# Modulated layer: convolution and attention mixer, then top-4-of-32 expert feed-forward

A Trainium2 kernel in raw Bass, and a series of changes to it. Each change is traced through the code, then its result is given.

The kernel gives each engine its own program in one block and orders them only by semaphores. SP streams weights by DMA into regions of one SBUF arena, the tensor engine multiplies and transposes into eight PSUM banks, and ACT and DVE move the results back to SBUF. The front part computes a convolution branch and an attention branch, mixes them into `x1`, and transposes `x1` for the router. The expert part works on pairs of 64-row blocks: a one-hot matmul gathers rows into banks 7 and 6, `gate_up` fills banks 4 and 5, `act_transpose` uses bank 7, `down` uses bank 6, and `scatter` adds into banks 0 to 3. On SP and the tensor engine, pairs 0 to 14 are unrolled and the remaining ones run in a `Fori` loop up to `n_pairs`; ACT's loop starts at pair 1.

## The inputs

The reference program's inputs, by name, type and shape:

~~~text
x: float32 [1, 256, 1024]
c: float32 [1, 1024]
w_ada: float32 [1, 1024, 6144]
b_ada: float32 [1, 6144]
norm_mix_g: float32 [1, 1024]
w_in: float32 [1, 1024, 5120]
b_in: float32 [1, 5120]
hy_conv_w: float32 [1, 3, 1536]
hy_conv_b: float32 [1, 1536]
filt_w1: float32 [1, 17, 64]
filt_b1: float32 [1, 64]
filt_w2: float32 [1, 64, 64]
filt_b2: float32 [1, 64]
filt_w3: float32 [1, 64, 64]
filt_b3: float32 [1, 64]
filt_w4: float32 [1, 64, 1024]
filt_freq: float32 [1, 64]
hy_d_skip: float32 [1, 512]
lambda_qk: float32 [1, 4, 64]
attn_subln_g: float32 [1, 128]
w_hy_out: float32 [1, 512, 1024]
w_attn_out: float32 [1, 512, 1024]
w_mix_out: float32 [1, 1024, 1024]
norm_ffn_g: float32 [1, 1024]
w_router: float32 [1, 1024, 32]
b_router: float32 [1, 32]
w_gate_up: float32 [1, 32, 1024, 2048]
b_gate_up: float32 [1, 32, 2048]
w_down: float32 [1, 32, 1024, 1024]
b_down: float32 [1, 32, 1024]
final_norm_g: float32 [1024]
~~~

## The kernel

This version passes the check below. Parts that the changes do not touch are left out, as marked.

~~~python
import math
from contextlib import ExitStack
import concourse.bass as bass
from concourse import mybir
F32 = mybir.dt.float32
I32 = mybir.dt.int32
U32 = mybir.dt.uint32
ALU = mybir.AluOpType
ACT = mybir.ActivationFunctionType
AX = mybir.AxisListType
P = 128
D = 1024
L = 256
TT = L // P
KD = D // P
HW = 512
CT = HW // P
HEADS = 4
E = 32
TOPK = 4
FE = 1024
SLOTS = 64
ITEMS = 48
EXTRA = ITEMS - E
EPS = 1e-5
LAM_INIT = 0.2
SLOPES = [2.0 ** (-8.0 * (h + 1) / HEADS) for h in range(HEADS)]
TWO_PI = 2.0 * math.pi
TAB = {}
# ... lines 30 to 34 left out
TABW = _at
# ... lines 36 to 70 left out
def build(nc, a, out):
    with ExitStack() as ctx:
        regions = {}
        top = [0]
        def region(name, words):
            regions[name] = (top[0], words)
            top[0] += words
# ... lines 78 to 85 left out
        arena = ctx.enter_context(nc.sbuf_tensor("arena", [P, top[0]], F32))
        table_i = ctx.enter_context(nc.sbuf_tensor("table_i", [1, 64], I32))
        ps = ctx.enter_context(nc.psum_tensor("ps", [P, 8, 512], F32))
        def at(name, off=0, words=None):
            o, w = regions[name]
            words = w - off if words is None else words
            assert off + words <= w, name
            return arena[:, o + off:o + off + words]
        def tab(name):
            o, w = TAB[name]
            return at("tab", o, w)
        def span(name, off, words):
            o = regions[name][0] + off
            return arena[:, o:o + words]
# ... lines 100 to 102 left out
        NJ, NC = 4, 2
# ... lines 104 to 109 left out
        Y = at("ur", 0, 2048).rearrange("p (f c) -> p f c", f=4)
# ... lines 111 to 147 left out
        def tiny(words):
            o = tiny_at[0]
            tiny_at[0] += words
            return at("tiny", o, words)
# ... lines 152 to 164 left out
        M = tiny(64).rearrange("p (t e) -> p t e", t=TT)
        G = tiny(64).rearrange("p (t e) -> p t e", t=TT)
# ... lines 167 to 177 left out
        GT = at("at", 0, 256)
        hTp = at("ht", 0, 1024).rearrange("p (k s) -> p k s", k=KD)
        Sel = at("ht", 1024, 256).rearrange("p (t s) -> p t s", t=TT)
        Wt = at("ht", 1280, 256).rearrange("p (t s) -> p t s", t=TT)
        Wtmp = at("ht", 1536, 256).rearrange("p (t s) -> p t s", t=TT)
        Pw = at("ht", 1792, 256).rearrange("p (t q) -> p t q", t=TT)
        actT = at("sc", 512, 512).rearrange("p (j s) -> p j s", j=4)
        act_o = at("sc", 0, 512)
        u_sb, s_sb, t_sb, g_sb = at("kt", 0, 512), at("kt", 512, 512), at("ve", 0, 512), at("ve", 512, 512)
        mask = at("cs", 0, 128).rearrange("p (i s) -> p i s", i=2)
        fin = at("xn").rearrange("p (t d) -> p t d", t=TT)
        zT = at("sc", 0, 256)
        w1, w2, w3 = at("sc", 256, 64), at("sc", 320, 64), at("sc", 384, 64)
        hid = at("qm", 0, 256)
        ang, turns = at("kt", 0, 256), at("kt", 256, 256)
        C_C, C_BHY, C_BQ, C_BK, C_BG, C_W, C_CB, C_DS, C_SG, C_F = 0, 8, 20, 24, 28, 44, 80, 92, 96, 97
        def col(c, p0=0, p1=P):
            return prmT[p0:p1, c:c + 1]
        def sem(name):
            return ctx.enter_context(nc.semaphore(name))
        names = """tab_in x_in prm_in filt_in decay_in dft_in inv_in ada_in lam_in bv_in br_in wr_in gain_in
            gub_in bd_in fg_in out_done res_ps bd_sb
            prm_zero qm_zero pad_zero prmT_ps prmT_sb sig_c silu_c
            f1_ps f2_ps f3_ps f4_ps ang_1 ang_2 ang_3 hid_1 hid_2 hid_3 filt_sb
            weighted x_sq xn_rdy xT_ps ada_used ada0_sb ada1_sb ada2_sb mc_ps
            mc_sb h1_sb h1_act kA_ps kN_ps kB_ps kA_sb kf_done
            u_ps u_sb v_sb vT_rdy vt_ps vt_sb V_ps Y_rdy yT_ps yhy_rdy lam_a lam_e
            s_ps s_sb negm_rdy exp_done a_rdy aT_ps aT_sb o_ps o_sq on_rdy oT_ps oT_sb
            rb_ps rb_sb pj_ps pj_sb gat_rdy mix_ps x1_rdy x2_rdy x1_sq rs_rdy xs_rdy x1T_ps bc_sb x1T_dve x1T_act exc_sb ga0_sb
            log_ps top_rdy top_exp m_rdy rank_ps cnt_ps cnt_sb ex_ps g_all gt_ps gt_sb tables sel0_rdy
            consumed tr_done sc_done ga_done pt_done
            g_rdy sig_rdy act_rdy actT_rdy y_rdy ga_sb pt_sb sel_rdy wt_rdy mask_rdy
            sc_tile fin_sq fin_rdy dve_step act_step dve_loop pool_step""".split()
        S = {n: sem(n) for n in names}
        s_front = [sem(f"front_in{j}") for j in range(6)]
        s_slot = [sem(f"slot_in{k}") for k in range(10)]
        s_last = [sem(f"last_down_in{c}") for c in range(4)]
        pj_bank = (0, 1, 4, 5)
        class Steps:
            def __init__(self, eng, s, base=0):
                self.eng, self.s, self.base, self.n = eng, s, base, 0
            def __call__(self, ins):
                ins.then_inc(self.s, 1)
                self.n += 1
                self.eng.wait_ge(self.s, self.base + self.n)
            def start(self, ins):
                ins.then_inc(self.s, 1)
                self.n += 1
        def sig(eng, ins, name, value):
            ins.then_inc(S[name], 1)
            eng.wait_ge(S[name], value)
# ... lines 229 to 249 left out
        def block_view(b):
            kind = b[0]
            k = {"ada": 2, "in": 8, "hy": 4, "att": 4, "mix": 4}[kind]
            return ring[where[b] % 6].rearrange("p (k n) -> p k n", k=k)
# ... lines 254 to 257 left out
        NS = len(slots)
        A0, DA, B0, DB, PAIR = 0, NJ, NJ + NC, 2 * NJ + NC, 2 * (NJ + NC)
        FIXED = E // 2 - 1
        fixed_slot = [(PAIR * FIXED + i) % NS for i in range(DB)]
        uses_before = [sum(n % NS == k for n in range(PAIR * FIXED)) for k in range(NS)]
        def place(p, i):
            if isinstance(p, int):
                n = PAIR * p + i
                return slots[n % NS], s_slot[n % NS], 16 * (n // NS + 1)
            k = fixed_slot[i]
            return slots[k], s_slot[k], p * 16 + 16 * (uses_before[k] + 1 - FIXED)
        def piece(c):
            return slots[fixed_slot[DA + c // 2]][:, 2048 * (c % 2):2048 * (c % 2 + 1)]
        def used(p, i):
            return p * PAIR + i
# ... lines 273 to 276 left out
        def _(sp):
            def wait_used(b):
# ... lines 279 to 283 left out
                elif kind == "mix":
                    sp.wait_ge(S["mix_ps"], 1 if i == 0 else 5)
                else:
                    sp.wait_ge(S["pj_ps"], KD)
            sp.dma_start(at("tab"), a["t_small"]).then_inc(S["tab_in"], 16)
            sp.wait_ge(S["prm_zero"], 1)
# ... lines 290 to 306 left out
            def gate_up(place_, expert, j):
                dst, landed, _ = place_
                src = w_gu[expert, j] if isinstance(expert, int) else w_gu[bass.ds(expert, 1), j]\
                    .rearrange("o p n -> p (o n)")
                sp.dma_start(dst, src).then_inc(landed, 16)
            def down(place_, expert, c):
                dst, landed, _ = place_
                src = w_dn[expert, c] if isinstance(expert, int) else w_dn[bass.ds(expert, 1), c]\
                    .rearrange("o p n -> p (o n)")
                sp.dma_start(dst, src).then_inc(landed, 16)
# ... lines 317 to 324 left out
            down(place(0, DA), 0, 0)
            sp.wait_ge(S["pj_sb"], KD)
            down(place(0, DA + 1), 0, 1)
            sp.dma_start(b_down[0:E, :], a["b_down"][0]).then_inc(S["bd_in"], 16)
# ... lines 329 to 332 left out
            gate_up(place(0, B0 + 2), 1, 2)
            sp.wait_ge(S["x1_rdy"], 5)
            sp.wait_ge(S["bc_sb"], 4)
            gate_up(place(0, B0 + 3), 1, 3)
            def free(p, i):
                sp.wait_ge(S["consumed"], used(p, i - NS + 1))
# ... lines 339 to 360 left out
            def expert_of(index):
                return sp.value_load(table_i[0:1, bass.ds(index, 1)], min_val=0, max_val=E - 1)
# ... lines 363 to 365 left out
            for p in range(1, FIXED):
                pair_of(p, 2 * p, 2 * p + 1)
            sp.wait_ge(S["tables"], 2)
            n_pairs = sp.value_load(table_i[0:1, 48:49], min_val=E // 2, max_val=ITEMS // 2)
            with sp.Fori(FIXED, n_pairs) as p:
# ... lines 371 to 381 left out
        def _(pool):
            nc.gpsimd.memset(prm, 0.0).then_inc(S["prm_zero"], 1)
            pool.wait_ge(S["filt_sb"], TT)
            nc.gpsimd.memset(at("qm"), 0.0).then_inc(S["qm_zero"], 1)
            pool.wait_ge(S["kB_ps"], 2)
            nc.gpsimd.memset(uraw[:, :, 0:1], 0.0).then_inc(S["pad_zero"], 1)
            nc.gpsimd.memset(uraw[:, :, 257:258], 0.0).then_inc(S["pad_zero"], 1)
        @block.tensor
        def _(pe):
            mm = pe.matmul
            def bank(b, n=512, o=0):
                return ps[:, b, o:o + n]
            def front_in(b):
                n = where[b]
                pe.wait_ge(s_front[n % 6], 16 * (n // 6 + 1))
                return block_view(b)
            pe.wait_ge(S["tab_in"], 16)
            pe.wait_ge(S["prm_in"], 16 * 11)
            pe.transpose(bank(3, 128), prm, ident).then_inc(S["prmT_ps"], 1)
            pe.wait_ge(S["filt_in"], 16 * 5)
            mm(ps[0:64, 0, 0:256], w1[0:17, :], zT[0:17, :], start=True, stop=True).then_inc(S["f1_ps"], 1)
            pe.wait_ge(S["hid_1"], 1)
            mm(ps[0:64, 1, 0:256], w2[0:64, :], hid[0:64, :], start=True, stop=True).then_inc(S["f2_ps"], 1)
            pe.wait_ge(S["hid_2"], 1)
            mm(ps[0:64, 2, 0:256], w3[0:64, :], hid[0:64, :], start=True, stop=True).then_inc(S["f3_ps"], 1)
            def ada_first(b, js):
                for j in js:
# ... lines 409 to 415 left out
            def ada_pair(g, b, pair):
                pe.wait_ge(S["weighted"], 2 * (g - 1) + pair + 1)
                w = block_view(("ada", g, 2 * pair))
                for q in range(4):
                    last = mm(ps[32 * q:32 * q + 32, b, :], ones[:, 0:32], w[:, 0, q * 512:(q + 1) * 512],
                              start=(pair == 0), stop=(pair == 1))
                last.then_inc(S["ada_used"], 2)
            def ada_cols(g, b):
                for j in range(4):
                    last = pe.transpose(bank(b, 128, j * 128), adr[g][:, j * P:(j + 1) * P], ident)
                return last
            def rows_turned(ks):
                for k in ks:
                    for t in range(TT):
                        last = pe.transpose(bank(k // 2, 128, (k % 2) * 256 + t * 128), xn[:, t, k * P:(k + 1) * P],
                                            ident)
                return last
# ... lines 433 to 436 left out
            for s in range(2):
                for t in range(TT):
                    mm(bank(4 + 2 * s + t), hid[0:64, t * P:(t + 1) * P], w4[0:64, s * HW:(s + 1) * HW],
                       start=True, stop=True).then_inc(S["f4_ps"], 1)
            ada_first(3, (1,))
            pe.wait_ge(S["xn_rdy"], 1)
# ... lines 443 to 446 left out
            def spectrum(b, f0, taps):
                for t in range(TT):
                    last = mm(bank(b), dft[:, t, f0:f0 + P], taps[:, t, :], start=(t == 0), stop=(t == TT - 1))
                return last
# ... lines 451 to 524 left out
            def weights_T(j):
                pe.wait_ge(S["a_rdy"], j + 1)
                if j >= 2:
                    pe.wait_ge(S["aT_sb"], j - 1)
                for k in range(TT):
                    last = pe.transpose(bank(3, 128, (j % 2) * 256 + k * 128), ab[j % 2][:, k * P:(k + 1) * P], ident)
                last.then_inc(S["aT_ps"], 1)
# ... lines 532 to 549 left out
            for k in range(KD):
                last = mm(bank(1, E), modc[:, 1, 2 + k // 4, k % 4:k % 4 + 1].to_broadcast([P, P]), wr[:, k, :],
                          start=(k == 0), stop=(k == KD - 1))
            last.then_inc(S["rb_ps"], 1)
            def attention_gate(i):
                m = i // 2
                if i % 2 == 0:
                    if m == 1:
                        pe.wait_ge(S["rb_sb"], 1)
                    elif m == 3:
                        pe.wait_ge(S["u_sb"], 15)
# ... lines 561 to 579 left out
            def heads_turned(t):
                pe.wait_ge(S["on_rdy"], t + 1)
                for h in range(HEADS):
                    last = pe.transpose(bank(3, 128, h * 128), on[:, h * P:(h + 1) * P], ident)
                last.then_inc(S["oT_ps"], 1)
            def project(i, src, w, o):
                for k in range(CT):
                    last = mm(bank(pj_bank[i % 4], 256, o), w[:, k, i * P:(i + 1) * P], src[:, k, :],
                              start=(k == 0), stop=(k == CT - 1))
                return last
            pe.wait_ge(S["aT_sb"], 2 * HEADS)
            heads_turned(0)
            pe.wait_ge(S["u_sb"], 18)
            for i in range(3):
                project(i, y_hyT, why, 0)
            pe.wait_ge(S["oT_sb"], 1)
            heads_turned(1)
            project(3, y_hyT, why, 0)
            pe.wait_ge(S["oT_sb"], TT)
            for i in range(KD):
                if i >= 4:
                    pe.wait_ge(S["pj_sb"], i - 3)
                    project(i, y_hyT, why, 0)
                project(i, y_atT, wat, 256).then_inc(S["pj_ps"], 1)
            mix = [front_in(("mix", i, 0)) for i in range(2)]
            def mixed(t, c0, n, k):
                return mm(bank(7 if c0 == 768 else 2 * t + c0 // 512, n), merged[:, k, t * P:(t + 1) * P],
                          mix[k // 4][:, k % 4, c0:c0 + n], start=(k == 0), stop=(k == KD - 1), skip_group_check=True)
            pe.wait_ge(S["pj_sb"], 6)
            for k in range(4):
                mixed(0, 0, 512, k)
                mixed(0, 512, 512, k)
                mixed(1, 0, 512, k)
                mixed(1, 512, 256, k)
                last = mixed(1, 768, 256, k)
            last.then_inc(S["mix_ps"], 1)
            for k in range(4, KD):
                if k >= 6:
                    pe.wait_ge(S["pj_sb"], k + 1)
                for h in range(2):
                    last = mixed(0, 512 * h, 512, k)
            last.then_inc(S["mix_ps"], 1)
            for k in range(4, KD):
                last = mixed(1, 0, 512, k)
            last.then_inc(S["mix_ps"], 1)
            turned_bank = ((4, 5), (6, 5))
            def residual_turned(t, ks):
                for k in ks:
                    last = pe.transpose(bank(turned_bank[t][k // 4], 128, (k % 4) * 128), x1[:, t, k * P:(k + 1) * P], ident)
                return last
            def router(t, ks):
                for k in ks:
                    last = mm(bank(4, E, 256 + E * t), hT[:, k, t * P:(t + 1) * P], wr_scaled[:, k, :],
                              start=(k == 0), stop=(k == KD - 1))
                return last
            pe.wait_ge(S["x1_rdy"], 2)
            residual_turned(0, range(KD)).then_inc(S["x1T_ps"], 1)
            for k in range(4, KD):
                last = mixed(1, 512, 256, k)
            last.then_inc(S["mix_ps"], 1)
            pe.wait_ge(S["x1_rdy"], 3)
            residual_turned(1, range(4)).then_inc(S["x1T_ps"], 1)
            for k in range(4, KD):
                last = mixed(1, 768, 256, k)
            last.then_inc(S["mix_ps"], 1)
            pe.wait_ge(S["rb_sb"], 2)
            pe.wait_ge(S["x1T_dve"], 1)
            pe.wait_ge(S["x1T_act"], 1)
            router(0, range(KD))
            pe.wait_ge(S["x1_rdy"], 5)
            residual_turned(1, range(4, KD)).then_inc(S["x1T_ps"], 1)
            pe.wait_ge(S["x1T_dve"], 2)
            pe.wait_ge(S["x1T_act"], 2)
            router(1, range(KD)).then_inc(S["log_ps"], 1)
            for t in range(TT):
                for h in range(2):
                    last = mm(bank(2 * t + h), ident, x1[:, t, h * 512:(h + 1) * 512],
                              start=True, stop=False, skip_group_check=True)
                last.then_inc(S["res_ps"], 1)
            pe.wait_ge(S["m_rdy"], 1)
            mm(bank(5, 32, 128), tri, M[:, 0, :], start=True, stop=True)
            mm(bank(5, 32, 160), ones, M[:, 0, :], start=True, stop=False)
            mm(bank(5, 32, 160), tri, M[:, 1, :], start=False, stop=True).then_inc(S["rank_ps"], 1)
            mm(bank(4, 32, 0), ones, M[:, 0, :], start=True, stop=False)
            mm(bank(4, 32, 0), ones, M[:, 1, :], start=False, stop=True)
            for t in range(TT):
                last = mm(ps[0:32, 4, 128:256], M[:, t, :], ones, start=(t == 0), stop=(t == TT - 1))
            last.then_inc(S["cnt_ps"], 1)
            def gather(p):
                pe.wait_ge(S["sel_rdy"], p + 1)
                for half in range(2):
                    b = 7 - half
                    for kk in range(4):
                        k = 4 * half + kk
                        for t in range(TT):
                            last = mm(bank(b, 128, kk * 128), xn[:, t, k * P:(k + 1) * P], Sel[:, t, :],
                                      start=(t == 0), stop=(t == TT - 1))
                    last.then_inc(S["ga_done"], 1)
            def gate_up(p, s):
                for h in range(2):
                    for b in range(2):
                        mm(ps[64 * h:64 * h + 64, 4 + b, :], mask[E * b:E * b + E, s, :],
                           sel_bias[E * b:E * b + E, h * 512:(h + 1) * 512], start=True, stop=False)
                first = B0 if s else A0
                for j in range(NJ):
                    w, landed, count = place(p, first + j)
                    pe.wait_ge(landed, count)
                    for kk in range(2):
                        k = 2 * j + kk
                        for b in range(2):
                            for h in range(2):
                                o = kk * 2048 + b * 1024 + h * 512
                                last = mm(ps[64 * h:64 * h + 64, 4 + b, :], hTp[:, k, s * 64:(s + 1) * 64],
                                          w[:, o:o + 512], start=False, stop=(k == KD - 1))
                    last.then_inc(S["consumed"], 1)
            def act_transpose():
                for j in range(4):
                    last = pe.transpose(bank(7, 128, j * 128), act_o[:, j * P:(j + 1) * P], ident)
                last.then_inc(S["tr_done"], 1)
            def down(pieces):
                n = KD // len(pieces)
                for c, (rows, landed, count) in enumerate(pieces):
                    pe.wait_ge(landed, count)
                    for qq in range(n):
                        q = n * c + qq
                        lhs = actT[:, q % 4, (q // 4) * 64:(q // 4) * 64 + 64]
                        for h in range(2):
                            last = mm(ps[64 * h:64 * h + 64, 6, :], lhs,
                                      rows[:, qq * D + h * 512:qq * D + (h + 1) * 512],
                                      start=(q == 0), stop=(q == 7))
                    if q % 4 == 3:
                        last.then_inc(S["consumed"], 1)
            def scatter(stop):
                for t in range(TT):
                    for h in range(2):
                        last = mm(bank(2 * t + h), Pw[:, t, :], y[:, h * 512:(h + 1) * 512],
                                  start=False, stop=stop, skip_group_check=True)
                    if stop and t < TT - 1:
                        last.then_inc(S["sc_tile"], 1)
                last.then_inc(S["sc_done"], 1)
            def place_weights():
                for t in range(TT):
                    last = pe.transpose(bank(7, 128, t * 128), Wt[:, t, :], ident)
                last.then_inc(S["pt_done"], 1)
            pe.wait_ge(S["gub_in"], 32)
            pe.wait_ge(S["sel0_rdy"], 1)
            pe.wait_ge(S["xs_rdy"], 1)
            for k in range(KD):
                mm(bank(7 - k // 4, 128, (k % 4) * 128), xn[:, 0, k * P:(k + 1) * P], Sel[:, 0, :],
                   start=(k % 4 == 0), stop=False, skip_group_check=True)
            pe.wait_ge(S["sel_rdy"], 1)
            pe.wait_ge(S["xs_rdy"], TT)
            for k in range(KD):
                last = mm(bank(7 - k // 4, 128, (k % 4) * 128), xn[:, 1, k * P:(k + 1) * P], Sel[:, 1, :],
                          start=False, stop=True, skip_group_check=True)
                if k % 4 == 3:
                    last.then_inc(S["ga_done"], 1)
            pe.wait_ge(S["cnt_sb"], 2)
            pe.wait_ge(S["ga0_sb"], 1)
            pe.wait_ge(S["ga_sb"], 1)
            mm(bank(6, 48, 384), cntT2[0:E, :], tri[0:E, 0:48], start=True, stop=True).then_inc(S["ex_ps"], 1)
            pe.wait_ge(S["mask_rdy"], 1)
            gate_up(0, 0)
            pe.wait_ge(S["exc_sb"], 1)
            pe.wait_ge(S["g_all"], TOPK)
            for t in range(TT):
                last = pe.transpose(ps[0:32, 6, 128 * t:128 + 128 * t], G[:, t, :], ident)
            last.then_inc(S["gt_ps"], 1)
            pe.wait_ge(S["gt_sb"], 1)
            pe.wait_ge(S["bd_sb"], 1)
            for t in range(TT):
                for h in range(2):
                    mm(bank(2 * t + h), GT[0:E, t * P:(t + 1) * P], b_down[0:E, h * 512:(h + 1) * 512],
                       start=False, stop=False, skip_group_check=True)
            def down_a(p):
                pe.wait_ge(S["act_rdy"], p * 2 + 1)
                act_transpose()
                pe.wait_ge(S["actT_rdy"], p * 2 + 1)
                down([place(p, DA + c) for c in range(NC)])
            def gate_up_b(p):
                gate_up(p, 1)
                pe.wait_ge(S["y_rdy"], p * 2 + 1)
                gather(p + 1)
            def down_b(p):
                pe.wait_ge(S["ga_sb"], p * 2 + 2)
                pe.wait_ge(S["act_rdy"], p * 2 + 2)
                act_transpose()
                pe.wait_ge(S["actT_rdy"], p * 2 + 2)
                pe.wait_ge(S["wt_rdy"], p + 1)
                place_weights()
                pe.wait_ge(S["ga_sb"], p * 2 + 3)
                if isinstance(p, int):
                    down([place(p, DB + c) for c in range(NC)])
                else:
                    down([(piece(c), s_last[c], p * 16 + 16 * (1 - FIXED)) for c in range(4)])
            down_a(0)
            gate_up_b(0)
            down_b(0)
            def pair_of(p):
                pe.wait_ge(S["mask_rdy"], p + 1)
                gate_up(p, 0)
                pe.wait_ge(S["y_rdy"], p * 2)
                pe.wait_ge(S["pt_sb"], p)
                scatter(False)
                down_a(p)
                gate_up_b(p)
                down_b(p)
            for p in range(1, FIXED):
                pair_of(p)
            pe.wait_ge(S["tables"], 2)
            n_pairs = pe.value_load(table_i[0:1, 48:49], min_val=E // 2, max_val=ITEMS // 2)
            with pe.Fori(FIXED, n_pairs) as p:
                pair_of(p)
            pe.wait_ge(S["y_rdy"], n_pairs * 2)
            pe.wait_ge(S["pt_sb"], n_pairs)
            scatter(True)
        @block.scalar
        def _(act):
            A = nc.scalar.activation
# ... lines 799 to 812 left out
            def bias_rows(g):
                for q in range(4):
                    o = g * 2048 + q * 512
                    act.dma_start(adr[g][32 * q:32 * q + 32, :], a["b_ada"][0, o:o + 512].partition_broadcast(32))\
                        .then_inc(S["ada_in"], 16)
            act.wait_ge(S["prmT_sb"], 1)
            sig(act, A(at("cs", 0, 8), prmT[:, C_C:C_C + 8], ACT.Sigmoid), "sig_c", 1)
            def sine(n):
                act.wait_ge(S[f"ang_{n}"], 1)
                A(hid[0:64, :], ang[0:64, :], ACT.Sin).then_inc(S[f"hid_{n}"], 1)
# ... lines 823 to 825 left out
            for t in range(TT):
                A(xn[:, t, :], x[:, t, :], ACT.Square, accum_out=ss[:, t:t + 1]).then_inc(S["x_sq"], 1)
            bias_rows(1)
            bias_rows(2)
# ... lines 830 to 868 left out
            for t in range(TT):
                act.wait_ge(S["vt_ps"], t + 1)
                A(vtc[:, t, :], ps[:, 3 + t, :], ACT.Copy).then_inc(S["vt_sb"], 1)
            for n in range(12, 16):
                evacuate(n)
            def every_partition(dst, g, q):
                for r in range(4):
                    last = A(dst[32 * r:32 * r + 32, :], adr[g][32 * q:32 * q + 32, :], ACT.Copy)
                last.then_inc(S["bc_sb"], 1)
            act.wait_ge(S["ada1_sb"], 1)
            every_partition(gate1B[:, 0:512], 1, 0)
            every_partition(gate1B[:, 512:1024], 1, 1)
            for j in range(2 * HEADS):
# ... lines 882 to 897 left out
                if j in (4, 7):
                    t = j // 4 - (j == 4)
                    act.wait_ge(S["o_ps"], 4 if j == 4 else 8)
                    if t:
                        act.wait_ge(S["on_rdy"], t)
                    A(at("bv"), ps[:, 6 + t, :], ACT.Square).then_inc(S["o_sq"], 1)
            for n, g in enumerate((at("uc", 2048, 1024), at("ur", 2048, 1024))):
                act.wait_ge(S["u_sb"], 16 + 2 * n)
                A(g, g, ACT.Sigmoid).then_inc(S["gat_rdy"], 1)
            act.wait_ge(S["s_ps"], 2 * HEADS)
            act.wait_ge(S["o_ps"], 2 * HEADS)
            act.wait_ge(S["ada2_sb"], 2)
            for h in range(2):
                every_partition(gate2B[:, 512 * h:512 * (h + 1)], 2, 2 + h)
            def row_squares(t, h, ready):
                act.wait_ge(S["x1_rdy"], ready)
                A(at("ve" if t else "kt", 512 * h, 512), x1[:, t, 512 * h:512 * (h + 1)], ACT.Square,
                  accum_out=ss4[:, 2 * t + h:2 * t + h + 1]).then_inc(S["x1_sq"], 1)
            def rows_over_norm(t):
                act.wait_ge(S["rs_rdy"], 1)
                act.wait_ge(S["res_ps"], t + 1)
                A(xn[:, t, :], x1[:, t, :], ACT.Copy, scale=rs[:, t:t + 1]).then_inc(S["xs_rdy"], 1)
            def columns_in(t, half):
                act.wait_ge(S["x1T_ps"], 1 + t + half * t)
                A(hT[:, 4 * half:4 * half + 4, t * P:(t + 1) * P],
                  ps[:, 5, :].rearrange("p (k t) -> p k t", k=4), ACT.Copy).then_inc(S["x1T_act"], 1)
            row_squares(0, 0, 1)
            row_squares(0, 1, 2)
            columns_in(0, 1)
            row_squares(1, 0, 3)
            row_squares(1, 1, 5)
            columns_in(1, 1)
            rows_over_norm(0)
            rows_over_norm(1)
            act.wait_ge(S["top_rdy"], 1)
            A(gexp, gexp, ACT.Exp).then_inc(S["top_exp"], 1)
            def sigmoid(i):
                act.wait_ge(S["g_rdy"], i + 1)
                A(s_sb, g_sb, ACT.Sigmoid, scale=1.702).then_inc(S["sig_rdy"], 1)
            def act_copy(i):
                act.wait_ge(S["tr_done"], i + 1)
                A(actT.rearrange("p j s -> p (j s)"), ps[:, 7, :], ACT.Copy).then_inc(S["actT_rdy"], 1)
            def gathered_half(p, half):
                act.wait_ge(S["ga_done"], p * 2 + (half + 1))
                for kk in range(4):
                    k = 4 * half + kk
                    last = A(hTp[:, k, :], ps[:, 7 - half, kk * P:(kk + 1) * P], ACT.Identity,
                             scale=gs2(k), bias=sh2(k))
                last.then_inc(S["ga_sb"], 1)
            gathered_half(0, 1)
            act.wait_ge(S["gt_ps"], 1)
            A(GT[0:E, :], ps[0:E, 6, 0:256], ACT.Copy).then_inc(S["gt_sb"], 1)
            def gathered(p):
                for half in range(2):
                    gathered_half(p, half)
            def pair_of(p):
                sigmoid(p * 2)
                act_copy(p * 2)
                sigmoid(p * 2 + 1)
                gathered(p + 1)
                act_copy(p * 2 + 1)
            pair_of(0)
            act.wait_ge(S["tables"], 2)
            n_pairs = act.value_load(table_i[0:1, 48:49], min_val=E // 2, max_val=ITEMS // 2)
            with act.Fori(1, n_pairs) as p:
# ... lines 963 to 972 left out
        def _(v):
            V = nc.vector
# ... lines 975 to 1021 left out
            step(V.tensor_scalar(xn[:, 0, :], x[:, 0, :], rs[:, 0:1], None, ALU.mult))
            V.tensor_scalar(xn[:, 1, :], x[:, 1, :], rs[:, 1:2], None, ALU.mult).then_inc(S["xn_rdy"], 1)
            v.wait_ge(S["f4_ps"], 4)
            v.wait_ge(S["decay_in"], 16)
# ... lines 1026 to 1039 left out
            def ada_columns(g, b):
                v.wait_ge(S["mc_ps"], g + 1)
                src = ps[:, b, :].rearrange("p (j q r) -> p q j r", j=4, q=4)[:, :, :, 0]
                sig(v, V.tensor_copy(modc[:, g, :, :], src), "mc_sb", g + 1)
            def modulated(shift, scale):
                for k in range(KD // 2):
                    last = V.tensor_scalar(hT[:, k, :], ps[:, k // 2, (k % 2) * 256:(k % 2) * 256 + 256],
                                           scale(k), shift(k), ALU.mult, ALU.add)
                return last
# ... lines 1049 to 1091 left out
            for t in range(TT):
                v.wait_ge(S["u_ps"], 11 + t)
                V.tensor_tensor(ve[:, t, :], ps[:, (10 + t) % 3, :], at("bv"), ALU.add).then_inc(S["v_sb"], 1)
            ada_rows(2, 7, 0)
            v.wait_ge(S["V_ps"], 4)
# ... lines 1097 to 1113 left out
            gs_cols = at("modc", 32, KD).unsqueeze(2).to_broadcast([P, KD, E])
            v.wait_ge(S["rb_ps"], 1)
            v.wait_ge(S["br_in"], 16)
            sig(v, V.tensor_tensor(at("br"), at("br"), ps[:, 1, 0:E], ALU.add), "rb_sb", 1)
# ... lines 1118 to 1141 left out
            def turned(j):
                v.wait_ge(S["aT_ps"], j + 1)
                if j >= 2:
                    v.wait_ge(S["o_ps"], j - 1)
                V.tensor_copy(aT[j % 2].rearrange("p k q -> p (k q)"), ps[:, 3, (j % 2) * 256:(j % 2) * 256 + 256])\
                    .then_inc(S["aT_sb"], 1)
# ... lines 1148 to 1156 left out
            def head_turned(t):
                v.wait_ge(S["oT_ps"], t + 1)
                V.tensor_scalar(y_atT[:, :, t * P:(t + 1) * P], ps[:, 3, :].rearrange("p (h q) -> p h q", h=HEADS),
                                col(C_SG), 1.0 - LAM_INIT, ALU.mult, ALU.mult).then_inc(S["oT_sb"], 1)
# ... lines 1161 to 1170 left out
            head_turned(1)
            mt = at("ab")
            for i in range(KD):
                v.wait_ge(S["pj_ps"], i + 1)
                v.wait_ge(S["gat_rdy"], i // 4 + 1)
                b = ps[:, pj_bank[i % 4], :]
                step(V.tensor_tensor(mt[:, 0:256], b[:, 0:256], gate_hy[:, i, :], ALU.mult))
                step(V.tensor_tensor(mt[:, 256:512], b[:, 256:512], gate_at[i], ALU.mult))
                sig(v, V.tensor_tensor(merged[:, i, :], mt[:, 0:256], mt[:, 256:512], ALU.add), "pj_sb", i + 1)
            v.wait_ge(S["bc_sb"], 2)
            def residual(t, c0, n, ready, count):
                v.wait_ge(S["mix_ps"], ready)
                b = 7 if c0 == 768 else 2 * t + c0 // 512
                step(V.tensor_tensor(flat[0][:, 0:n], ps[:, b, 0:n], gate1B[:, c0:c0 + n], ALU.mult))
                sig(v, V.tensor_tensor(x1[:, t, c0:c0 + n], x[:, t, c0:c0 + n], flat[0][:, 0:n], ALU.add), "x1_rdy", count)
            def columns_in(t, ready):
                v.wait_ge(S["x1T_ps"], ready)
                V.tensor_copy(hT[:, 0:4, t * P:(t + 1) * P], ps[:, 4 + 2 * t, :].rearrange("p (k t) -> p k t", k=4))\
                    .then_inc(S["x1T_dve"], 1)
            residual(0, 0, 512, 2, 1)
            residual(0, 512, 512, 2, 2)
            residual(1, 0, 512, 3, 3)
            columns_in(0, 1)
            residual(1, 512, 256, 4, 4)
            residual(1, 768, 256, 5, 5)
            columns_in(1, 2)
            v.wait_ge(S["x1_sq"], 4)
            step(V.tensor_tensor(ss, ss4.rearrange("p (t h) -> p t h", t=TT)[:, :, 0],
                                 ss4.rearrange("p (t h) -> p t h", t=TT)[:, :, 1], ALU.add))
            rstd(rs, ss, D, S["rs_rdy"])
            v.wait_ge(S["log_ps"], 1)
            v.wait_ge(S["rs_rdy"], 1)
            for t in range(TT):
                step(V.scalar_tensor_tensor(log[:, t, :], ps[:, 4, 256 + E * t:256 + E * t + E], rs[:, t:t + 1], at("br"),
# ... lines 1205 to 1210 left out
            step(V.tensor_tensor(oh, iota[:, 0:E].unsqueeze(1).unsqueeze(1).to_broadcast([P, TOPK, TT, E]),
                                 which.unsqueeze(3).to_broadcast([P, TOPK, TT, E]), ALU.is_equal))
            sig(v, V.tensor_reduce(M, oh.rearrange("p k t e -> p t e k"), AX.X, ALU.add), "m_rdy", 1)
            topv = top8[:, :, 0:TOPK].rearrange("p t k -> p k t")
            sig(v, V.tensor_tensor(gexp, topv, topv[:, 0, :].unsqueeze(1).to_broadcast([P, TOPK, TT]), ALU.subtract),
                "top_rdy", 1)
            v.wait_ge(S["rank_ps"], 1)
            step(V.tensor_copy(rank, ps[:, 5, 128:192].rearrange("p (t e) -> p t e", t=TT)))
            for t in range(TT):
                for e in range(2):
                    last = V.tensor_scalar(Sel[:, t, e * SLOTS:(e + 1) * SLOTS], iota[:, 0:SLOTS],
                                           rank[:, t, e:e + 1], M[:, t, e:e + 1], ALU.is_equal, ALU.mult)
                    if e == 0:
                        step.start(last)
                    else:
                        v.wait_ge(S["dve_step"], step.n)
                        last.then_inc(S["sel_rdy" if t else "sel0_rdy"], 1)
            def rows_of(p):
                src = ohI[:, bass.ds(p * 2, 2)] if not isinstance(p, int) else ohI[:, 2 * p:2 * p + 2]
                V.tensor_copy(mask, src.unsqueeze(2).to_broadcast([P, 2, SLOTS])).then_inc(S["mask_rdy"], 1)
            rows_of(0)
            def blocks_beyond(dst, cnt, tmp, signal=None):
                step(V.tensor_scalar(dst, cnt, 64.0, None, ALU.is_gt))
                for n, edge in enumerate((128.0, 192.0)):
                    step(V.tensor_scalar(tmp, cnt, edge, None, ALU.is_gt))
                    ins = V.tensor_tensor(dst, dst, tmp, ALU.add)
                    sig(v, ins, signal, n + 1) if signal else step(ins)
            v.wait_ge(S["cnt_ps"], 1)
            blocks_beyond(cntT2[0:E, :], ps[0:E, 4, 128:256], cntT[0:E, :], "cnt_sb")
            blocks_beyond(nov, ps[:, 4, 0:32], tmpe)
            def positions():
                step(V.tensor_tensor(inc, exc[:, 0:E], nov, ALU.add))
                step(V.tensor_tensor(tmpe, exc[:, 0:E], tab("item")[:, 0:E], ALU.subtract))
                step(V.tensor_scalar(tmpe, tmpe, 31.0, None, ALU.add))
                wide = lambda c: c.unsqueeze(1).to_broadcast([P, TT, E])
                step(V.tensor_scalar(wrk, rank, 64.0, None, ALU.is_ge))
                step(V.tensor_tensor(wrk, wrk, wide(tmpe), ALU.mult))
                step(V.tensor_tensor(wrk, wrk, wide(tab("item")[:, 0:E]), ALU.add))
                step(V.scalar_tensor_tensor(wrk2, wrk, 64.0, rank, ALU.mult, ALU.add))
                for k in range(TOPK):
                    step(V.tensor_tensor(pos_k[:, k, :, :], oh[:, k, :, :], wrk2, ALU.mult))
                step(V.tensor_reduce(pk, pos_k, AX.X, ALU.add))
# ... lines 1253 to 1259 left out
            def select(st):
                for k in range(TOPK):
                    for t in range(TT):
# ... lines 1263 to 1267 left out
                        if k == TOPK - 1 and t == TT - 1:
                            ins.then_inc(S["sel_rdy"], 1)
                        else:
                            st(ins)
# ... lines 1272 to 1281 left out
            def advance(st):
                st(V.tensor_scalar(pk, pk, -128.0, None, ALU.add))
            def y_copy(done, s):
                v.wait_ge(S["consumed"], done)
                for h in range(2):
                    last = V.tensor_tensor(y[64 * s:64 * s + 64, 512 * h:512 * (h + 1)], ps[64 * h:64 * h + 64, 6, :],
                                           gate2B[64 * h:64 * h + 64, 512 * h:512 * (h + 1)], ALU.mult)
                last.then_inc(S["y_rdy"], 1)
            def placed(p):
                v.wait_ge(S["pt_done"], p + 1)
                V.tensor_copy(Pw.rearrange("p t q -> p (t q)"), ps[:, 7, 0:256]).then_inc(S["pt_sb"], 1)
            v.wait_ge(S["ga_done"], 1)
            for k in range(4):
                last = V.tensor_scalar(hTp[:, k, :], ps[:, 7, k * P:(k + 1) * P], gs2(k), sh2(k), ALU.mult, ALU.add)
            last.then_inc(S["ga0_sb"], 1)
            v.wait_ge(S["ex_ps"], 1)
            sig(v, V.tensor_copy(exc, ps[:, 6, 384:432]), "exc_sb", 1)
            positions()
            v.wait_ge(S["top_exp"], 1)
            step(V.tensor_tensor(gsum, gexp[:, 0, :], gexp[:, 1, :], ALU.add))
            step(V.tensor_tensor(gsum, gsum, gexp[:, 2, :], ALU.add))
            step(V.tensor_tensor(gsum, gsum, gexp[:, 3, :], ALU.add))
            step(V.reciprocal(gden, gsum))
            step(V.tensor_tensor(gk, gexp, gden.unsqueeze(1).to_broadcast([P, TOPK, TT]), ALU.mult))
            for k in range(TOPK):
                g2 = gk[:, k, :].unsqueeze(2).to_broadcast([P, TT, E])
                if k == 0:
                    sig(v, V.tensor_tensor(G, oh[:, 0, :, :], g2, ALU.mult), "g_all", 1)
                else:
                    step(V.tensor_tensor(wrk, oh[:, k, :, :], g2, ALU.mult))
                    sig(v, V.tensor_tensor(G, G, wrk, ALU.add), "g_all", k + 1)
            step(V.tensor_tensor(cmpI, inc.unsqueeze(1).to_broadcast([P, EXTRA, E]),
                                 tab("item")[:, 0:EXTRA].unsqueeze(2).to_broadcast([P, EXTRA, E]), ALU.is_le))
# ... lines 1315 to 1324 left out
            sig(v, V.tensor_copy(table_i[0:1, 48:51], pairs_f[0:1, 0:3]), "tables", 2)
            v.wait_ge(S["bc_sb"], 4)
            v.wait_ge(S["bd_in"], 16)
            sig(v, V.tensor_tensor(b_down[0:E, :], b_down[0:E, :], gate2B[0:E, :], ALU.mult), "bd_sb", 1)
            def pair_of(p, st):
# ... lines 1330 to 1337 left out
                advance(st)
                v.wait_ge(S["ga_done"], p * 2 + 2)
                select(st)
                if not isinstance(p, int):
# ... lines 1342 to 1346 left out
            pair_of(0, step)
            v.wait_ge(S["tables"], 2)
            n_pairs = v.value_load(table_i[0:1, 48:49], min_val=E // 2, max_val=ITEMS // 2)
            PER = 2 * 2 + (TOPK * TT + TOPK - 2) + 1 + (TOPK * TT - 1)
# ... lines 1351 to 1363 left out
def kernel(**inputs):
# ... lines 1365 to 1369 left out
    for name, value in list(inputs.items()) + list(host_tables().items()):
# ... lines 1371 to 1377 left out
        aps[name] = nc.dram_tensor("in_" + name, v.shape, mybir.dt.from_np(v.dtype), kind="ExternalInput").ap()
    out = nc.dram_tensor("out_0", (1, L, D), F32, kind="ExternalOutput").ap()
# ... lines 1380 to 1383 left out
~~~

## The check

Each version is built for the chip and then run in the instruction-level simulator with its race detector on. The run must end, and the outputs must be finite and agree with the reference within bounds. A version can fail by a data race (a PSUM bank conflict among them), a semaphore race, a deadlock, NaN or inf, wrong values, a read of memory that it has not written, or a refusal by the build. The simulator fills memory that was never written with NaN and refuses most reads of bytes that still belong to an earlier tile.

## Change 1, to the kernel above

~~~diff
--- before.py
+++ after.py
@@ -722,18 +722,8 @@
                     last = pe.transpose(bank(7, 128, t * 128), Wt[:, t, :], ident)
                 last.then_inc(S["pt_done"], 1)
             pe.wait_ge(S["gub_in"], 32)
-            pe.wait_ge(S["sel0_rdy"], 1)
-            pe.wait_ge(S["xs_rdy"], 1)
-            for k in range(KD):
-                mm(bank(7 - k // 4, 128, (k % 4) * 128), xn[:, 0, k * P:(k + 1) * P], Sel[:, 0, :],
-                   start=(k % 4 == 0), stop=False, skip_group_check=True)
-            pe.wait_ge(S["sel_rdy"], 1)
             pe.wait_ge(S["xs_rdy"], TT)
-            for k in range(KD):
-                last = mm(bank(7 - k // 4, 128, (k % 4) * 128), xn[:, 1, k * P:(k + 1) * P], Sel[:, 1, :],
-                          start=False, stop=True, skip_group_check=True)
-                if k % 4 == 3:
-                    last.then_inc(S["ga_done"], 1)
+            gather(0)
             pe.wait_ge(S["cnt_sb"], 2)
             pe.wait_ge(S["ga0_sb"], 1)
             pe.wait_ge(S["ga_sb"], 1)
~~~

The tensor engine's first gather, which summed the two token tiles in separate passes behind `sel0_rdy` and `sel_rdy`, becomes a call to `gather(0)` after both `xs_rdy` counts. Two things are to be checked: whether `sel_rdy` at 1 covers every write to `Sel`, tile 0 included, and whether each column group's `start` in `gather` leaves the other sums in banks 7 and 6 intact.

DVE writes `Sel` four times, in the order (t, e) = (0, 0), (0, 1), (1, 0), (1, 1). The two `e == 0` writes go through `step.start`, (0, 1) raises `sel0_rdy`, and (1, 1) raises `sel_rdy` to 1. The `v.wait_ge(S["dve_step"], step.n)` stands after each `e == 1` write in the program, so it holds (1, 0) back until (0, 0) has finished but does not hold (1, 1) back until (1, 0) has finished. The Trainium skill's page "PSUM — Partial Sum Buffer" calls VectorE's queue strict FIFO. The four writes therefore run in that order, and the increment attached to (1, 1) comes after all of them. The kernel before the change rests on the same order, where `sel0_rdy` from (0, 1) has to cover (0, 0). `xs_rdy` at `TT` covers both tiles of `xn`.

In `gather` the loop over `t` is innermost. Each 128-column group gets its `t == 0` matmul with `start` and its `t == 1` matmul directly after. A later group's `start` clears the bank's written bits but not its data, as the same page states, and by then every earlier group holds both terms and receives no more. The running group's bits come from its own first matmul, so its second adds. `ga_done` rises after bank 7 and after bank 6, the counts 1 and 2 that DVE and `gathered_half(0, 1)` await.

Verdict: it passes the check.

Result: the version passed the check.

## Change 2, on top of change 1

~~~diff
--- before.py
+++ after.py
@@ -203,8 +203,8 @@
             mc_sb h1_sb h1_act kA_ps kN_ps kB_ps kA_sb kf_done
             u_ps u_sb v_sb vT_rdy vt_ps vt_sb V_ps Y_rdy yT_ps yhy_rdy lam_a lam_e
             s_ps s_sb negm_rdy exp_done a_rdy aT_ps aT_sb o_ps o_sq on_rdy oT_ps oT_sb
-            rb_ps rb_sb pj_ps pj_sb gat_rdy mix_ps x1_rdy x2_rdy x1_sq rs_rdy xs_rdy x1T_ps bc_sb x1T_dve x1T_act exc_sb ga0_sb
-            log_ps top_rdy top_exp m_rdy rank_ps cnt_ps cnt_sb ex_ps g_all gt_ps gt_sb tables sel0_rdy
+            rb_ps rb_sb pj_ps pj_sb gat_rdy mix_ps x1_rdy x2_rdy x1_sq rs_rdy xs_rdy x1T_ps bc_sb x1T_sb exc_sb
+            log_ps top_rdy top_exp m_rdy rank_ps cnt_ps cnt_sb ex_ps g_all gt_ps gt_sb tables top_sb
             consumed tr_done sc_done ga_done pt_done
             g_rdy sig_rdy act_rdy actT_rdy y_rdy ga_sb pt_sb sel_rdy wt_rdy mask_rdy
             sc_tile fin_sq fin_rdy dve_step act_step dve_loop pool_step""".split()
@@ -643,13 +643,11 @@
                 last = mixed(1, 768, 256, k)
             last.then_inc(S["mix_ps"], 1)
             pe.wait_ge(S["rb_sb"], 2)
-            pe.wait_ge(S["x1T_dve"], 1)
-            pe.wait_ge(S["x1T_act"], 1)
+            pe.wait_ge(S["x1T_sb"], 2)
             router(0, range(KD))
             pe.wait_ge(S["x1_rdy"], 5)
             residual_turned(1, range(4, KD)).then_inc(S["x1T_ps"], 1)
-            pe.wait_ge(S["x1T_dve"], 2)
-            pe.wait_ge(S["x1T_act"], 2)
+            pe.wait_ge(S["x1T_sb"], 4)
             router(1, range(KD)).then_inc(S["log_ps"], 1)
             for t in range(TT):
                 for h in range(2):
@@ -725,8 +723,7 @@
             pe.wait_ge(S["xs_rdy"], TT)
             gather(0)
             pe.wait_ge(S["cnt_sb"], 2)
-            pe.wait_ge(S["ga0_sb"], 1)
-            pe.wait_ge(S["ga_sb"], 1)
+            pe.wait_ge(S["ga_sb"], 2)
             mm(bank(6, 48, 384), cntT2[0:E, :], tri[0:E, 0:48], start=True, stop=True).then_inc(S["ex_ps"], 1)
             pe.wait_ge(S["mask_rdy"], 1)
             gate_up(0, 0)
@@ -751,13 +748,13 @@
                 pe.wait_ge(S["y_rdy"], p * 2 + 1)
                 gather(p + 1)
             def down_b(p):
-                pe.wait_ge(S["ga_sb"], p * 2 + 2)
+                pe.wait_ge(S["ga_sb"], p * 2 + 3)
                 pe.wait_ge(S["act_rdy"], p * 2 + 2)
                 act_transpose()
                 pe.wait_ge(S["actT_rdy"], p * 2 + 2)
                 pe.wait_ge(S["wt_rdy"], p + 1)
                 place_weights()
-                pe.wait_ge(S["ga_sb"], p * 2 + 3)
+                pe.wait_ge(S["ga_sb"], p * 2 + 4)
                 if isinstance(p, int):
                     down([place(p, DB + c) for c in range(NC)])
                 else:
@@ -910,7 +907,7 @@
             def columns_in(t, half):
                 act.wait_ge(S["x1T_ps"], 1 + t + half * t)
                 A(hT[:, 4 * half:4 * half + 4, t * P:(t + 1) * P],
-                  ps[:, 5, :].rearrange("p (k t) -> p k t", k=4), ACT.Copy).then_inc(S["x1T_act"], 1)
+                  ps[:, 5, :].rearrange("p (k t) -> p k t", k=4), ACT.Copy).then_inc(S["x1T_sb"], 1)
             row_squares(0, 0, 1)
             row_squares(0, 1, 2)
             columns_in(0, 1)
@@ -1176,7 +1173,7 @@
             def columns_in(t, ready):
                 v.wait_ge(S["x1T_ps"], ready)
                 V.tensor_copy(hT[:, 0:4, t * P:(t + 1) * P], ps[:, 4 + 2 * t, :].rearrange("p (k t) -> p k t", k=4))\
-                    .then_inc(S["x1T_dve"], 1)
+                    .then_inc(S["x1T_sb"], 1)
             residual(0, 0, 512, 2, 1)
             residual(0, 512, 512, 2, 2)
             residual(1, 0, 512, 3, 3)
@@ -1210,11 +1207,11 @@
                 for e in range(2):
                     last = V.tensor_scalar(Sel[:, t, e * SLOTS:(e + 1) * SLOTS], iota[:, 0:SLOTS],
                                            rank[:, t, e:e + 1], M[:, t, e:e + 1], ALU.is_equal, ALU.mult)
-                    if e == 0:
+                    if (t, e) == (TT - 1, 1):
+                        v.wait_ge(S["dve_step"], step.n)
+                        last.then_inc(S["sel_rdy"], 1)
+                    else:
                         step.start(last)
-                    else:
-                        v.wait_ge(S["dve_step"], step.n)
-                        last.then_inc(S["sel_rdy" if t else "sel0_rdy"], 1)
             def rows_of(p):
                 src = ohI[:, bass.ds(p * 2, 2)] if not isinstance(p, int) else ohI[:, 2 * p:2 * p + 2]
                 V.tensor_copy(mask, src.unsqueeze(2).to_broadcast([P, 2, SLOTS])).then_inc(S["mask_rdy"], 1)
@@ -1283,7 +1280,7 @@
             v.wait_ge(S["ga_done"], 1)
             for k in range(4):
                 last = V.tensor_scalar(hTp[:, k, :], ps[:, 7, k * P:(k + 1) * P], gs2(k), sh2(k), ALU.mult, ALU.add)
-            last.then_inc(S["ga0_sb"], 1)
+            last.then_inc(S["ga_sb"], 1)
             v.wait_ge(S["ex_ps"], 1)
             sig(v, V.tensor_copy(exc, ps[:, 6, 384:432]), "exc_sb", 1)
             positions()
~~~

The change merges `x1T_dve` and `x1T_act` into `x1T_sb`, folds `ga0_sb` into `ga_sb` with adjusted counts, and signals `Sel` through `sel_rdy` alone. Two things are to be checked: whether `x1T_sb` at 2 implies that both engines' `columns_in` copies for tile 0 are done, and whether each `ga_sb` count in `down_b` names exactly the evacuations it needs.

`columns_in` runs four times: on DVE for tiles 0 and 1 behind `x1T_ps` 1 and 2, on ACT behind 1 and 3. Ahead of `pe.wait_ge(S["x1T_sb"], 2)` the tensor engine has already issued `residual_turned(0, range(KD))`, `residual_turned(1, range(4))` and all five `mix_ps` increments. DVE can therefore finish `residual(1, 768, 256, 5, 5)` and both of its copies, taking `x1T_sb` to 2 alone, while ACT is still in `row_squares(0, 1, 2)`. `router(0, range(KD))` would then read `hT[:, 4:8]` of tile 0 before ACT writes it. DVE's second increment is not ordered after the wait for 2, so that count does not name one copy from each engine.

The `ga_sb` counts do hold. DVE's half 0 and `gathered_half(0, 1)` make 2, and the third increment needs `ga_done` 3, which `gather(1)` gives after that wait. `gathered(p + 1)` brings `p * 2 + 3` for bank 7 and `p * 2 + 4` for bank 6, matching `act_transpose` and `down`. The fault is the shared `x1T_sb`.

Verdict: it fails with a semaphore race.

Result: the version failed with a semaphore race.

~~~text
SemaphoreRace: DVE (I-4938) increments semaphore 191:x1T_sb from 2 to 3 and is not ordered after PE (I-1395)'s wait for it >= 2, which can be met by Activation (I-4219) (incremented it to 1) and also by this update: on hardware the wait may pass after either.
~~~

## Change 3, on top of change 1

~~~diff
--- before.py
+++ after.py
@@ -204,7 +204,7 @@
             u_ps u_sb v_sb vT_rdy vt_ps vt_sb V_ps Y_rdy yT_ps yhy_rdy lam_a lam_e
             s_ps s_sb negm_rdy exp_done a_rdy aT_ps aT_sb o_ps o_sq on_rdy oT_ps oT_sb
             rb_ps rb_sb pj_ps pj_sb gat_rdy mix_ps x1_rdy x2_rdy x1_sq rs_rdy xs_rdy x1T_ps bc_sb x1T_dve x1T_act exc_sb ga0_sb
-            log_ps top_rdy top_exp m_rdy rank_ps cnt_ps cnt_sb ex_ps g_all gt_ps gt_sb tables sel0_rdy
+            log_ps top_rdy top_exp m_rdy rank_ps cnt_ps cnt_sb ex_ps g_all gt_ps gt_sb tables top_sb
             consumed tr_done sc_done ga_done pt_done
             g_rdy sig_rdy act_rdy actT_rdy y_rdy ga_sb pt_sb sel_rdy wt_rdy mask_rdy
             sc_tile fin_sq fin_rdy dve_step act_step dve_loop pool_step""".split()
@@ -607,11 +607,9 @@
                           mix[k // 4][:, k % 4, c0:c0 + n], start=(k == 0), stop=(k == KD - 1), skip_group_check=True)
             pe.wait_ge(S["pj_sb"], 6)
             for k in range(4):
-                mixed(0, 0, 512, k)
-                mixed(0, 512, 512, k)
-                mixed(1, 0, 512, k)
-                mixed(1, 512, 256, k)
-                last = mixed(1, 768, 256, k)
+                for t in range(TT):
+                    for h in range(2):
+                        last = mixed(t, 512 * h, 512, k)
             last.then_inc(S["mix_ps"], 1)
             for k in range(4, KD):
                 if k >= 6:
@@ -622,10 +620,9 @@
             for k in range(4, KD):
                 last = mixed(1, 0, 512, k)
             last.then_inc(S["mix_ps"], 1)
-            turned_bank = ((4, 5), (6, 5))
             def residual_turned(t, ks):
                 for k in ks:
-                    last = pe.transpose(bank(turned_bank[t][k // 4], 128, (k % 4) * 128), x1[:, t, k * P:(k + 1) * P], ident)
+                    last = pe.transpose(bank(4 + 2 * t + k // 4, 128, (k % 4) * 128), x1[:, t, k * P:(k + 1) * P], ident)
                 return last
             def router(t, ks):
                 for k in ks:
@@ -1210,11 +1207,11 @@
                 for e in range(2):
                     last = V.tensor_scalar(Sel[:, t, e * SLOTS:(e + 1) * SLOTS], iota[:, 0:SLOTS],
                                            rank[:, t, e:e + 1], M[:, t, e:e + 1], ALU.is_equal, ALU.mult)
-                    if e == 0:
+                    if (t, e) == (TT - 1, 1):
+                        v.wait_ge(S["dve_step"], step.n)
+                        last.then_inc(S["sel_rdy"], 1)
+                    else:
                         step.start(last)
-                    else:
-                        v.wait_ge(S["dve_step"], step.n)
-                        last.then_inc(S["sel_rdy" if t else "sel0_rdy"], 1)
             def rows_of(p):
                 src = ohI[:, bass.ds(p * 2, 2)] if not isinstance(p, int) else ohI[:, 2 * p:2 * p + 2]
                 V.tensor_copy(mask, src.unsqueeze(2).to_broadcast([P, 2, SLOTS])).then_inc(S["mask_rdy"], 1)
~~~

The change issues the first four `mixed` steps as full 512-column halves, moves the second tile's last transposes to bank 7, and signals `Sel` once through `sel_rdy`. Two things are to be checked: whether the bank that `residual(1, 768, 256, 5, 5)` reads holds all eight `k` terms, and whether the scalar `columns_in(1, 1)` reads the bank that `residual_turned(1, range(4, KD))` writes.

For `k` from 0 to 3 and `t = 1`, `h = 1`, the new loop calls `mixed(1, 512, 512, k)`. With `c0 == 512` the output is bank 3, all 512 columns. For `k` from 4 to 7 the kernel still calls `mixed(1, 768, 256, k)`, and `bank(7 if c0 == 768 ...)` puts that in bank 7. `start=(k == 0)` is false for all four of these, so they add to or overwrite whatever earlier work left in bank 7. `residual(1, 768, 256, 5, 5)` reads bank 7, which never received terms 0 to 3 of those columns; they sit in columns 256 to 511 of bank 3, which no residual reads. `x1` is wrong for tokens 128 to 255 in columns 768 to 1023.

`residual_turned(1, range(4, KD))` now writes bank 4 + 2 + 1 = 7, while the scalar `columns_in(1, 1)` still copies `ps[:, 5, :]`. Bank 5 holds tile 0's transposes for `k` 4 to 7, so tile 1's router logits are also wrong. This second fault comes later in the data flow, after `x1` is already damaged. Both are ordered by semaphores, so the output carries wrong numbers.

Verdict: it gives wrong values.

Result: the version gave wrong values.

~~~text
output 0 (1, 256, 1024): relative error 3.397e-01 (under 2e-2 is asked for); farthest at (0, 226, 789): -6.573888778686523 for 139.13287353515625
~~~

## Change 4, to the kernel above

~~~diff
--- before.py
+++ after.py
@@ -761,7 +761,7 @@
                 pe.wait_ge(S["y_rdy"], p * 2 + 1)
                 gather(p + 1)
             def down_b(p):
-                pe.wait_ge(S["ga_sb"], p * 2 + 2)
+                pe.wait_ge(S["ga_sb"], p * 2 + 3)
                 pe.wait_ge(S["act_rdy"], p * 2 + 2)
                 act_transpose()
                 pe.wait_ge(S["actT_rdy"], p * 2 + 2)
~~~

The change raises the first `ga_sb` wait in `down_b` from `p * 2 + 2` to `p * 2 + 3`, ahead of `act_transpose`. Two things are to be checked: whether the scalar engine reaches `p * 2 + 3` without needing a `tr_done` that the tensor engine gives only after this wait, and whether that count covers the reads of bank 7 by `gathered_half` before `act_transpose` overwrites it.

ACT raises `ga_sb` once for `gathered_half(0, 1)`, because pair 0's other half is counted on `ga0_sb`. Each `gathered(p + 1)` then adds two: `p * 2 + 2` after half 0 and `p * 2 + 3` after half 1. ACT's `pair_of` places `gathered(p + 1)` after `sigmoid(p * 2 + 1)` and before `act_copy(p * 2 + 1)`. The only `tr_done` needed on the way is `p * 2 + 1`, from `down_a(p)`, already issued. The old count also required ACT to be past `sigmoid(p * 2 + 1)`; the added increment needs only `ga_done` at `p * 2 + 4`, and `gather(p + 1)` in `gate_up_b(p)` gives that ahead of `down_b(p)`. For `p = 0` these are `ga_sb` 3 and `ga_done` 4, both reachable.

`gathered_half(p + 1, 0)` reads bank 7 and half 1 reads bank 6. Both precede the count `p * 2 + 3`, so `act_transpose` overwrites bank 7 only after its readers. The later wait for the same value passes at once, and bank 6 is free for `down`. Increment `p * 2 + 4` needs `gather(p + 2)`, which follows both waits.

Verdict: it passes the check.

Result: the version passed the check.

## Change 5, to the kernel above

~~~diff
--- before.py
+++ after.py
@@ -767,7 +767,7 @@
                 pe.wait_ge(S["actT_rdy"], p * 2 + 2)
                 pe.wait_ge(S["wt_rdy"], p + 1)
                 place_weights()
-                pe.wait_ge(S["ga_sb"], p * 2 + 3)
+                pe.wait_ge(S["ga_sb"], p * 2 + 4)
                 if isinstance(p, int):
                     down([place(p, DB + c) for c in range(NC)])
                 else:
~~~

The change raises the `ga_sb` wait ahead of the down projection in `down_b` from `p * 2 + 3` to `p * 2 + 4`. Two things are to be checked: whether the `gathered_half` calls that can run by then bring `ga_sb` to `p * 2 + 4`, given that `ga0_sb` counts separately, and whether the wait covers the reads of bank 6 before `down` overwrites it.

Take `p = 0`, where the new wait asks for 4. ACT has raised `ga_sb` once in `gathered_half(0, 1)`, since half 0 of pair 0 is copied by DVE and counted on `ga0_sb`. `gathered(1)` adds two, giving 3. The fourth increment belongs to `gathered_half(2, 0)`, which waits for `ga_done` 5. The tensor engine has given 4, two from the first gather and two from `gather(1)`; `gather(2)` sits in `gate_up_b(1)`, behind this wait. The engine waits on work that it would itself have to enable.

The circle closes sooner as well. Before `gathered(2)`, ACT must pass `sigmoid(2)`, which needs `g_rdy` 3, and the products for that block come from `gate_up(1, 0)`, also behind the wait. `consumed` stays at 4 + 2 + 4 = 10, because the last two increments of pair 0 come from the `down` being held, so DVE's `y_copy` of the second block has no finished sum either.

As for bank 6, `gathered_half(1, 1)` is its last reader and brings `ga_sb` to 3. The wait names an increment that protects nothing and cannot arrive: a deadlock.

Verdict: it deadlocks.

Result: the version deadlocked.

~~~text
DeadlockException: Deadlock detected!
simulate(): machine quiescent with 9 timeline(s) still parked — deadlock:
  Core 0: DVE waits for PE, PE waits for ACT, ACT waits for DVE.
  The program has branches, so an instruction said to be still to come may never run.
  Core 0: DVE is stuck at I-5186 (TensorTensor, kernel.py:1287): consumed (Sem208) is 10 and must be >= 12. PE I-1608 (Matmult, kernel.py:707) would add 1, but comes 8 instructions after I-1600, where PE is stuck; 181 more instructions would add to it.
  Core 0: PE is stuck at I-1600 (EventSemaphore, just before kernel.py:707): ga_sb (Sem218) is 3 and must be >= 4. ACT I-4299 (Activation, kernel.py:944) would add 1, but comes 8 instructions after I-4282, where ACT is stuck; 1 more instruction would add to it.
[cut]
~~~

## Change 6, on top of change 1

~~~diff
--- before.py
+++ after.py
@@ -203,8 +203,8 @@
             mc_sb h1_sb h1_act kA_ps kN_ps kB_ps kA_sb kf_done
             u_ps u_sb v_sb vT_rdy vt_ps vt_sb V_ps Y_rdy yT_ps yhy_rdy lam_a lam_e
             s_ps s_sb negm_rdy exp_done a_rdy aT_ps aT_sb o_ps o_sq on_rdy oT_ps oT_sb
-            rb_ps rb_sb pj_ps pj_sb gat_rdy mix_ps x1_rdy x2_rdy x1_sq rs_rdy xs_rdy x1T_ps bc_sb x1T_dve x1T_act exc_sb ga0_sb
-            log_ps top_rdy top_exp m_rdy rank_ps cnt_ps cnt_sb ex_ps g_all gt_ps gt_sb tables sel0_rdy
+            rb_ps rb_sb pj_ps pj_sb gat_rdy mix_ps x1_rdy x2_rdy x1_sq rs_rdy xs_rdy x1T_ps bc_sb x1T_sb exc_sb
+            log_ps top_rdy top_exp m_rdy rank_ps cnt_ps cnt_sb ex_ps g_all gt_ps gt_sb tables top_sb
             consumed tr_done sc_done ga_done pt_done
             g_rdy sig_rdy act_rdy actT_rdy y_rdy ga_sb pt_sb sel_rdy wt_rdy mask_rdy
             sc_tile fin_sq fin_rdy dve_step act_step dve_loop pool_step""".split()
@@ -603,7 +603,7 @@
                 project(i, y_atT, wat, 256).then_inc(S["pj_ps"], 1)
             mix = [front_in(("mix", i, 0)) for i in range(2)]
             def mixed(t, c0, n, k):
-                return mm(bank(7 if c0 == 768 else 2 * t + c0 // 512, n), merged[:, k, t * P:(t + 1) * P],
+                return mm(bank(2 * t + c0 // 512, n, c0 % 512), merged[:, k, t * P:(t + 1) * P],
                           mix[k // 4][:, k % 4, c0:c0 + n], start=(k == 0), stop=(k == KD - 1), skip_group_check=True)
             pe.wait_ge(S["pj_sb"], 6)
             for k in range(4):
@@ -643,13 +643,11 @@
                 last = mixed(1, 768, 256, k)
             last.then_inc(S["mix_ps"], 1)
             pe.wait_ge(S["rb_sb"], 2)
-            pe.wait_ge(S["x1T_dve"], 1)
-            pe.wait_ge(S["x1T_act"], 1)
+            pe.wait_ge(S["x1T_sb"], 2)
             router(0, range(KD))
             pe.wait_ge(S["x1_rdy"], 5)
             residual_turned(1, range(4, KD)).then_inc(S["x1T_ps"], 1)
-            pe.wait_ge(S["x1T_dve"], 2)
-            pe.wait_ge(S["x1T_act"], 2)
+            pe.wait_ge(S["x1T_sb"], 4)
             router(1, range(KD)).then_inc(S["log_ps"], 1)
             for t in range(TT):
                 for h in range(2):
@@ -725,8 +723,7 @@
             pe.wait_ge(S["xs_rdy"], TT)
             gather(0)
             pe.wait_ge(S["cnt_sb"], 2)
-            pe.wait_ge(S["ga0_sb"], 1)
-            pe.wait_ge(S["ga_sb"], 1)
+            pe.wait_ge(S["ga_sb"], 2)
             mm(bank(6, 48, 384), cntT2[0:E, :], tri[0:E, 0:48], start=True, stop=True).then_inc(S["ex_ps"], 1)
             pe.wait_ge(S["mask_rdy"], 1)
             gate_up(0, 0)
@@ -751,13 +748,13 @@
                 pe.wait_ge(S["y_rdy"], p * 2 + 1)
                 gather(p + 1)
             def down_b(p):
-                pe.wait_ge(S["ga_sb"], p * 2 + 2)
+                pe.wait_ge(S["ga_sb"], p * 2 + 3)
                 pe.wait_ge(S["act_rdy"], p * 2 + 2)
                 act_transpose()
                 pe.wait_ge(S["actT_rdy"], p * 2 + 2)
                 pe.wait_ge(S["wt_rdy"], p + 1)
                 place_weights()
-                pe.wait_ge(S["ga_sb"], p * 2 + 3)
+                pe.wait_ge(S["ga_sb"], p * 2 + 4)
                 if isinstance(p, int):
                     down([place(p, DB + c) for c in range(NC)])
                 else:
@@ -910,7 +907,7 @@
             def columns_in(t, half):
                 act.wait_ge(S["x1T_ps"], 1 + t + half * t)
                 A(hT[:, 4 * half:4 * half + 4, t * P:(t + 1) * P],
-                  ps[:, 5, :].rearrange("p (k t) -> p k t", k=4), ACT.Copy).then_inc(S["x1T_act"], 1)
+                  ps[:, 4 + 2 * t + half, :].rearrange("p (k t) -> p k t", k=4), ACT.Copy).then_inc(S["x1T_sb"], 1)
             row_squares(0, 0, 1)
             row_squares(0, 1, 2)
             columns_in(0, 1)
@@ -1170,13 +1167,13 @@
             v.wait_ge(S["bc_sb"], 2)
             def residual(t, c0, n, ready, count):
                 v.wait_ge(S["mix_ps"], ready)
-                b = 7 if c0 == 768 else 2 * t + c0 // 512
-                step(V.tensor_tensor(flat[0][:, 0:n], ps[:, b, 0:n], gate1B[:, c0:c0 + n], ALU.mult))
-                sig(v, V.tensor_tensor(x1[:, t, c0:c0 + n], x[:, t, c0:c0 + n], flat[0][:, 0:n], ALU.add), "x1_rdy", count)
+                o = c0 % 512
+                step(V.tensor_tensor(flat[0][:, o:o + n], ps[:, 2 * t + c0 // 512, o:o + n], gate1B[:, c0:c0 + n], ALU.mult))
+                sig(v, V.tensor_tensor(x1[:, t, c0:c0 + n], x[:, t, c0:c0 + n], flat[0][:, o:o + n], ALU.add), "x1_rdy", count)
             def columns_in(t, ready):
                 v.wait_ge(S["x1T_ps"], ready)
                 V.tensor_copy(hT[:, 0:4, t * P:(t + 1) * P], ps[:, 4 + 2 * t, :].rearrange("p (k t) -> p k t", k=4))\
-                    .then_inc(S["x1T_dve"], 1)
+                    .then_inc(S["x1T_sb"], 1)
             residual(0, 0, 512, 2, 1)
             residual(0, 512, 512, 2, 2)
             residual(1, 0, 512, 3, 3)
@@ -1210,11 +1207,11 @@
                 for e in range(2):
                     last = V.tensor_scalar(Sel[:, t, e * SLOTS:(e + 1) * SLOTS], iota[:, 0:SLOTS],
                                            rank[:, t, e:e + 1], M[:, t, e:e + 1], ALU.is_equal, ALU.mult)
-                    if e == 0:
+                    if (t, e) == (TT - 1, 1):
+                        v.wait_ge(S["dve_step"], step.n)
+                        last.then_inc(S["sel_rdy"], 1)
+                    else:
                         step.start(last)
-                    else:
-                        v.wait_ge(S["dve_step"], step.n)
-                        last.then_inc(S["sel_rdy" if t else "sel0_rdy"], 1)
             def rows_of(p):
                 src = ohI[:, bass.ds(p * 2, 2)] if not isinstance(p, int) else ohI[:, 2 * p:2 * p + 2]
                 V.tensor_copy(mask, src.unsqueeze(2).to_broadcast([P, 2, SLOTS])).then_inc(S["mask_rdy"], 1)
@@ -1283,7 +1280,7 @@
             v.wait_ge(S["ga_done"], 1)
             for k in range(4):
                 last = V.tensor_scalar(hTp[:, k, :], ps[:, 7, k * P:(k + 1) * P], gs2(k), sh2(k), ALU.mult, ALU.add)
-            last.then_inc(S["ga0_sb"], 1)
+            last.then_inc(S["ga_sb"], 1)
             v.wait_ge(S["ex_ps"], 1)
             sig(v, V.tensor_copy(exc, ps[:, 6, 384:432]), "exc_sb", 1)
             positions()
~~~

The change puts both 256-column pieces of `mixed` for tile 1 in bank 3, moves the scalar `columns_in` to bank `4 + 2 * t + half`, and merges several semaphores. Two things are to be checked: whether the scalar `columns_in` reads the banks `turned_bank` gives `residual_turned`, and whether the two pieces' `start` flags at `k == 0` preserve each other's partial sums.

The scalar `columns_in` reads bank `4 + 2 * t + half`: 5 for tile 0 and 7 for tile 1. `turned_bank` is still `((4, 5), (6, 5))`, so tile 1's transposes for `k` 4 to 7 go to bank 5 and ACT would copy bank 7 instead.

At `k == 0`, `mixed(1, 512, 256, 0)` and then `mixed(1, 768, 256, 0)` both start in bank 3. The second start clears the bits of columns 0 to 255, so the first piece's `k == 1` matmul overwrites its `k == 0` term.

A third fault is met first. After `mix_ps` 4, DVE's `residual(1, 512, 256, 4, 4)` reads bank 3. The tensor engine waits only for `x1_rdy` 3, given before that read, and then writes columns 256 to 511 of bank 3 for `mix_ps` 5. Nothing orders the two, and the Trainium skill's PSUM page makes the same bank and quadrant a collision even for disjoint columns. Tile 1's `columns_in` copies, where bank 7 is misread and the shared `x1T_sb` count of 2 becomes ambiguous, come later; the lost term shows only in the output.

Verdict: it fails with a data race.

Result: the version failed with a data race.

~~~text
PsumBankConflict: PSUM bank conflict (core 0): DVE READ(ps) and the earlier PE WRITE(ps) both use PSUM bank 3, partitions 0-31, and nothing orders them: the earlier instruction is PE instruction #610 and engine DVE is only synchronized with PE instructions through #602. Two engines may not access one 2048-byte PSUM bank within the same 32-partition quadrant at the same time, reads included and whether or not their bytes overlap (here partitions 0-127 on PE and 0-127 on DVE): the bank is one single-ported RAM per partition and the hardware does not arbitrate. On trn2 the NEFF runs to completion and NRT reports TRAINIUM_NC_ERROR_TYPE_PSUM_COLLISION (NRT_EXEC_COMPLETED_WITH_ERR, code 1004), a colliding read can return corrupted data and a colliding Activation or DVE write is mostly dropped; measured for every pairing of a PE write, an Activation read or write and a DVE read or write in one block, clean across quadrants and across banks. Order the two with a semaphore wait, or put them on different banks. (neuron-cc's scheduler fences such pairs, in a pass concourse does not run; Tile serializes the accesses to each PSUM bank.)
[cut]
~~~
